# A change to a kernel

A Trainium2 kernel in Tile. Each change is traced through the code before it is run; then its result is given, and at the end why.

## The inputs

From the reference program:

~~~python
D_MODEL = 1024
BATCH = 1
SEQ = 512
DEPTH = 1
A_WIDTH = 256
A_GROUPS = 4
A_GDIM = A_WIDTH // A_GROUPS
CHUNK = 128
B_WIDTH = 256
POOL_WINDOWS = (2, 4, 8, 16)
B_GROUPS = len(POOL_WINDOWS)
B_GDIM = B_WIDTH // B_GROUPS
C_HEADS = 4
C_HEAD_DIM = 64
C_VDIM = 2 * C_HEAD_DIM
C_QK_WIDTH = C_HEADS * 2 * C_HEAD_DIM
C_V_WIDTH = C_HEADS * C_VDIM
Q_BLOCK = 128
N_BUCKETS = 32
MAX_EXACT = 16
MAX_DISTANCE = 128
IN_COLS = 2 * A_WIDTH + B_WIDTH + 2 * C_QK_WIDTH + C_V_WIDTH
N_BRANCH = 3
D_FF = 2816
CONV_WIDTH = 3
EPS = 1e-6
N_MIXERS = 3
ATTN_GROUPS = ((128, 1), (512, 4), (2048, 16))
ATTN_N_GROUPS = len(ATTN_GROUPS)
ATTN_HEADS_PER_GROUP = 8
ATTN_HEAD_DIM = 64
ATTN_BLOCK = 128
ATTN_GROUP_WIDTH = ATTN_HEADS_PER_GROUP * ATTN_HEAD_DIM
ATTN_IN_WIDTH = ATTN_N_GROUPS * 3 * ATTN_GROUP_WIDTH
CONV_CHANNELS = D_MODEL
CONV_WIDTH_2 = 31
HGRN_EXPAND = 128
HGRN_HEADS = D_MODEL // HGRN_EXPAND
HGRN_KEY_DIM = HGRN_HEADS * HGRN_EXPAND
HGRN_CHUNK = 64
FFN_HIDDEN = 2816
def setup_inputs(seed=0):
    out = dict(first_inputs(seed))
    for name, value in second_inputs(seed + 1).items():
        if name != "x":
            out[name + "_2"] = value
    return out
def setup_inputs(seed=0):
    import zlib
    import numpy as np
    out = dict(_drawn_inputs(seed))
    spreads = {}
    factors = {'b_gate': 8.0,
     'sgu_ln_g': 4.446,
     'sgu_ln_b': 8.0,
     'sgu_b': 3.424,
     'diff_lam': 7.683,
     'conv_b': 8.0,
     'mixer_norm_2': 8.0,
     'ffn_norm_2': 3.841,
     'attn_q_gain_2': 8.0,
     'attn_k_gain_2': 8.0,
     'ffn_conv_b_2': 3.982}
    for name, (base, spread) in spreads.items():
        noise = np.random.default_rng([zlib.crc32(name.encode()), seed]).standard_normal(out[name].shape)
        drawn = base * np.exp(spread * noise) if base else spread * noise
        out[name] = jnp.asarray(drawn.astype(out[name].dtype))
    for name, factor in factors.items():
        out[name] = (out[name] * factor).astype(out[name].dtype)
    return out
~~~

## The kernel

This version passes the check below. Parts that the changes do not touch are left out, as marked.

~~~python
import math
from contextlib import ExitStack
import numpy as np
import concourse.bass as bass
import concourse.tile as tile
from concourse import mybir
import concourse._compat as _compat
def _quiet(msg, *args, **kwargs):
    pass
_compat.warn_once_per_call_stack = _quiet
_compat.log.warn_once_per_call_stack = _quiet
try:
    bass.log.warn_once_per_call_stack = _quiet
except Exception:
    pass
F32 = mybir.dt.float32
F32R = mybir.dt.float32r
AF = mybir.ActivationFunctionType
OP = mybir.AluOpType
AX = mybir.AxisListType
PSUM = bass.MemoryType.PSUM
DRAM = bass.MemoryType.DRAM
S = 512
D = 1024
KT = 8
FT = 22
LA = 2
RAW = 4
WARM = 11
NSLOT = 53
NDUO = 12
BIG = 1e30
_COLS = {}
# ... lines 34 to 40 left out
NPRM = _n
def build(tc, a, dump=None, mark=lambda *x: None):
    nc = tc.nc
    te, ve, ac, po = nc.tensor, nc.vector, nc.scalar, nc.gpsimd
    ctx = ExitStack()
    with ctx:
        cp = ctx.enter_context(tc.tile_pool(name="cp", bufs=1))
        wp = ctx.enter_context(tc.tile_pool(name="wp", bufs=1))
        sp = ctx.enter_context(tc.tile_pool(name="sp", bufs=1))
        tp = ctx.enter_context(tc.tile_pool(name="tp", bufs=1))
        ps = ctx.enter_context(tc.tile_pool(name="ps", bufs=1, space=PSUM))
        dr = ctx.enter_context(tc.tile_pool(name="dr", bufs=1, space=DRAM))
        ctx.enter_context(tc.manual_schedule())
        def slot(name, dt=F32):
            return sp.tile([128, S], dt, name=name, tag="s", bufs=NSLOT)
        def duo(name, dt=F32R):
            t = sp.tile([128, 2, S], dt, name=name, tag="d", bufs=NDUO)
            return t
        def acc(name="acc"):
            return ps.tile([128, S], F32, name=name, tag="acc", bufs=4)
        def misc(name="ms"):
            return ps.tile([128, S], F32, name=name, tag="ms", bufs=4)
        def tiny(name, w):
            return tp.tile([128, w], F32, name=name, tag=f"t{w}", bufs=6 if w < 64 else 2)
        def f(t):
            return t.bitcast(F32)
        def mm(out, l, r, start, stop):
            te.matmul(out, l, r, start=start, stop=stop, skip_group_check=True)
        now = [0]
        early = {}
        def later(k, fn, *args):
            early.setdefault(now[0] + k, []).append((fn, args))
        def mm3(out, lh, ll, rh, rl, start, stop):
            mm(out, lh, rh, start, False)
            mm(out, lh, rl, False, False)
            mm(out, ll, rh, False, stop)
        def tt(out, x, y, op, eng=None):
            (eng or ve).tensor_tensor(out, x, y, op=op)
        def stt(out, x, s, y, o0, o1):
            ve.scalar_tensor_tensor(out, x, s, y, op0=o0, op1=o1)
        def split(src, name, n=S):
            hi = slot(name + "h", F32R)
            lo = slot(name + "l", F32R)
            ac.activation(hi[:, :n], src, AF.Copy)
            tt(lo[:, :n], src, f(hi)[:, :n], OP.subtract)
            return hi, lo
        def split_to(src, hi, lo):
            ac.activation(hi, src, AF.Copy)
            tt(lo, src, f(hi), OP.subtract)
        def D_(key, idx, t):
            if dump is not None and key in dump:
                nc.sync.dma_start(dump[key][idx], t)
        prm = cp.tile([128, NPRM], F32, name="prm")
        identf = cp.tile([128, 128], F32, name="identf")
        ones = cp.tile([128, 128], F32, name="ones")
        mh = cp.tile([128, 32], F32, name="mh")
        hb = cp.tile([128, 24], F32, name="hb")
        nlam = cp.tile([128, 8], F32, name="nlam")
        gsub = cp.tile([128, 1], F32, name="gsub")
        gg2 = cp.tile([128, 8], F32, name="gg2")
        gq = cp.tile([128, 3], F32, name="gq")
        def P(key, i=0, n=1):
            o, w = _COLS[key]
            assert i + n <= w
            return prm[:, o + i:o + i + n]
        units = []
        fills = {}
        label = {}
        def unit(src, n, fn, post=None, name=None, defer=0):
            if name is not None:
                label[name] = len(units)
            units.append((src, n, fn, post, defer))
        def at(u, fn, *args):
            fills.setdefault(u, []).append((fn, args))
        raws, hls = {}, {}
        def load(j):
            if j < len(units):
                src, n = units[j][:2]
                raws[j] = wp.tile([128, 1024], F32, name="wr", tag="wr", bufs=RAW)
                nc.sync.dma_start(raws[j][:, :n], src)
        def prep_hi(j):
            if j < len(units):
                n = units[j][1]
                hi = wp.tile([128, 1024], F32R, name="wh", tag="wh", bufs=LA + 2)
                ac.activation(hi[:, :n], raws[j][:, :n], AF.Copy)
                hls[j] = hi
        def prep_lo(j):
            if j < len(units):
                n = units[j][1]
                lo = wp.tile([128, 1024], F32R, name="wl", tag="wl", bufs=LA + 1)
                tt(lo[:, :n], raws.pop(j)[:, :n], f(hls[j])[:, :n], OP.subtract)
                hls[j] = (hls[j], lo)
        def fm(out, hl, j0, n, xh, xl, k0, start, stop):
            hi, lo = hl
            for k in range(n):
                c = slice((j0 + k) * 128, (j0 + k + 1) * 128)
                mm3(out, hi[:, c], lo[:, c], xh[k0 + k], xl[k0 + k],
                    start and k == 0, stop and k == n - 1)
        def tm_group(srcs, xhl, post, name, defer=0):
            st = {}
            for c in range(4):
# ... lines 142 to 155 left out
                unit(srcs[c], 1024, fn, (lambda: post(st["p"])) if c == 3 else None,
                     f"{name}{c}", defer)
        def compact(src, out):
            p = misc("cs")
            te.matmul(p, ones, src, start=True, stop=True)
            for b in range(4):
                t = tiny("dg", 128)
                ve.tensor_tensor_reduce(out=t, in0=p[:, 128 * b:128 * b + 128], in1=identf, scale=1.0,
                                        scalar=0.0, op0=OP.mult, op1=OP.add, accum_out=out[:, b:b + 1])
        def rpow(out, src, n):
            po.tensor_tensor(out, src, mh[:, :n], op=OP.pow)
        def bcast_rows(cols, name):
            p = misc(name + "p")
            for b in range(4):
                te.transpose(p[:, 128 * b:128 * b + 128], cols[:, b:b + 1].to_broadcast([128, 128]),
                             identf)
            return p
        def keep(p, name):
            t = slot(name)
            ac.activation(t, p, AF.Copy)
            return t
        X, XH, XL = {}, {}, {}
        R = {}
        ACC = {}
        def accumulate(key, sq, m, eng=None):
            if m == 0:
                ACC[key] = [sq]
            elif m < 7:
                n = slot(key + "acc")
                tt(n, ACC[key][0], sq, OP.add, eng or po)
                ACC[key] = [n]
            else:
                tt(sq, ACC[key][0], sq, OP.add)
                ACC[key] = [sq]
        def norm_in(m, src, g, key):
            XH[m] = slot("xh", F32R)
            XL[m] = slot("xl", F32R)
            ac.activation(XH[m], src, AF.Copy, scale=g)
            stt(XL[m], src, g, f(XH[m]), OP.mult, OP.subtract)
        def square(m, src, key, scale=1.0, eng=None):
            sq = slot("sq")
            ac.activation(sq, src, AF.Square, scale=scale)
            accumulate(key, sq, m, eng)
        def r_a(key, n, eps, rk):
            m = tiny("ms4", 4)
            compact(ACC.pop(key)[0], m)
            ve.tensor_scalar(m, m, 1.0 / n, eps, op0=OP.mult, op1=OP.add)
            R[rk] = cp.tile([128, 4], F32, name=rk)
            rpow(R[rk], m, 4)
        def r_b(rk):
            R[rk + "b"] = keep(bcast_rows(R[rk], rk), rk + "b")
        UV, GM = {}, {}
        def uv_post(p):
            for b in range(4):
                UV[b] = slot("uv")
                ac.activation(UV[b], p[b], AF.Gelu, scale=R["r1"][:, b:b + 1])
        lnrow = slot("lnrow")
        def gm_ln():
            st = tp.tile([128, 4, 6], F32, name="bst")
            mv = tp.tile([128, 4, 2], F32, name="bmv")
# ... lines 216 to 222 left out
            vs = []
            def s1():
                for b in range(4):
                    v = slot("vn")
                    ve.tensor_scalar(v[:, :256], UV[b][:, 256:512], mv[:, b, 0:1], rs[:, b:b + 1],
                                     op0=OP.subtract, op1=OP.mult)
                    tt(v[:, :256], v[:, :256], lnrow[:, :256], OP.mult, po)
                    tt(v[:, :256], v[:, :256], lnrow[:, 256:], OP.add, po)
                    vs.append(v)
                later(2, s2)
            def s2():
                GM["hi"] = [slot("vh", F32R) for _ in range(2)]
                GM["lo"] = [slot("vl", F32R) for _ in range(2)]
                for b in range(4):
                    for g in range(2):
                        c = slice(128 * b, 128 * b + 128)
                        split_to(vs[b][:, 128 * g:128 * g + 128], GM["hi"][g][:, c], GM["lo"][g][:, c])
            later(1, s1)
        wsT = {}
        def ws_prep():
            w = slot("ws")
            nc.gpsimd.dma_start(w, a["wsT"])
            m = slot("wsm")
            po.affine_select(m.rearrange("p (g t) -> p g t", g=4), w.rearrange("p (g t) -> p g t", g=4),
                             pattern=[[0, 4], [1, 128]], base=0, channel_multiplier=-1,
                             compare_op=OP.is_ge, fill=0.0)
            wsT["m"] = m
        def ws_split():
            wsT["h"], wsT["l"] = split(wsT["m"], "ws")
            pw["h"], pw["l"] = split(pw["w"][:, :256], "pw", 256)
        YA = {}
        def gm_mix():
            GM["y"] = []
            for gp in range(2):
                p = misc("gmx")
                hi = GM["hi"][gp].rearrange("p (c e d) -> p c e d", c=4, e=2)
                lo = GM["lo"][gp].rearrange("p (c e d) -> p c e d", c=4, e=2)
                y = slot("gy")
                for e in range(2):
                    g = 2 * gp + e
                    o = p[:, 256 * e:256 * e + 256].rearrange("p (c d) -> p c d", c=4)
                    l = slice(128 * g, 128 * g + 128)
                    mm3(o, wsT["h"][:, l], wsT["l"][:, l], hi[:, :, e, :], lo[:, :, e, :], True, True)
                yv = y.rearrange("p (c e d) -> p c e d", c=4, e=2)
                for e in range(2):
                    g = 2 * gp + e
                    for b in range(4):
                        stt(yv[:, b, e, :], p[:, 256 * e + 64 * b:256 * e + 64 * b + 64],
                            P("sgu_b", g), UV[b][:, 64 * g:64 * g + 64], OP.add, OP.mult)
                GM["y"].append(y)
        def gm_tr():
            for gp in range(2):
                p = misc("gtr")
                for b in range(4):
                    te.transpose(p[:, 128 * b:128 * b + 128], GM["y"][gp][:, 128 * b:128 * b + 128],
                                 identf)
                YA[gp] = split(p, "ya")
            GM.clear()
            UV.clear()
        VH = {}
        def v_post(p):
            for b in range(4):
                if b % 2 == 0:
                    dh, dl = duo("Vh"), duo("Vl")
                h, l = dh[:, b % 2, :], dl[:, b % 2, :]
                ac.activation(h, p[b], AF.Copy, scale=R["r1"][:, b:b + 1])
                stt(l, p[b], R["r1"][:, b:b + 1], f(h), OP.mult, OP.subtract)
                VH[b] = (h, l)
        Q, K = {}, {}
        def q_post(h, p):
            t = slot("qt")
            stt(t, p, -0.125, R["r1b"], OP.mult, OP.mult)
            Q[h] = split(t, "q")
        def k_post(h, p):
            t = slot("kt")
            tt(t, p, R["r1b"], OP.mult)
            K[h] = split(t, "k")
        ZB, YB, pw = {}, {}, {}
        def b_post(t, p):
            z = slot("zb")
            tt(z, p, R["r1b"], OP.mult)
            ZB[t] = z
        def pool_prep():
            w = slot("pw")
            ve.memset(w[:, :256], 0.0)
            for g in range(4):
                h = 64 * (g % 2)
                nc.gpsimd.dma_start(w[h:h + 64, 128 * (g // 2) + h:128 * (g // 2) + h + 64],
                                    a["pool_w"][g])
            pw["w"] = w
        def pool_win(t):
            z = ZB[t]
            prev, sh = z, 1
            win = slot("win")
            for lev in range(2 if t == 0 else 4):
                n = slot("wsum")
                tt(n[:, sh:], prev[:, sh:], prev[:, :S - sh], OP.add, po)
                po.tensor_copy(n[:, :sh], prev[:, :sh])
                w = 2 * sh
                for half in range(2):
                    if w == (2, 4, 8, 16)[2 * t + half]:
                        r = slice(64 * half, 64 * half + 64)
                        c = _COLS["cinv"][0] + 16 * t
                        po.tensor_scalar(win[r, 16:], n[r, 16:], 1.0 / w, None, op0=OP.mult)
                        tt(win[r, :16], n[r, :16], prm[r, c:c + 16], OP.mult, po)
                prev, sh = n, w
            d = slot("pd")
            tt(d, win, z, OP.subtract, po)
            ZB[t] = d
        def pool_split():
            for t in range(2):
                ZB[t] = split(ZB[t], "pd")
        def pool_mm():
            for t in range(2):
                p = misc("pl")
                c = slice(128 * t, 128 * t + 128)
                mm3(p, pw["h"][:, c], pw["l"][:, c], ZB[t][0], ZB[t][1], True, True)
                h, l = slot("ybh", F32R), slot("ybl", F32R)
                ac.activation(h, p, AF.Copy, scale=P("pool_scale", t))
                stt(l, p, P("pool_scale", t), f(h), OP.mult, OP.subtract)
                YB[t] = (h, l)
            ZB.clear()
        strip = {}
        def bias_load():
            oh, oh2 = slot("oh"), slot("oh2")
            rb = cp.tile([33, 4], F32, name="rb")
            nc.gpsimd.dma_start(oh[:33], a["oh"][:, :512])
            nc.gpsimd.dma_start(oh2[:33, :128], a["oh"][:, 512:])
            nc.gpsimd.dma_start(rb[:32], a["rel_bias"])
            ve.memset(rb[32:33], -BIG)
            strip["in"] = (oh, oh2, rb)
        def bias_prep():
# ... lines 355 to 358 left out
            bs = sp.tile([128, 2, S], F32, name="bs", tag="d", bufs=NDUO)
# ... lines 360 to 362 left out
            d = dr.tile([4, 128 * 641], F32, name="bd")
# ... lines 364 to 369 left out
        def lam_prep():
            t = slot("lt")
            for i in range(2):
                ve.tensor_tensor_reduce(out=t[:, :64], in0=lamrow[:, 128 * i:128 * i + 64],
                                        in1=lamrow[:, 128 * i + 64:128 * i + 128], scale=1.0,
                                        scalar=0.0, op0=OP.mult, op1=OP.add,
                                        accum_out=nlam[:, i:i + 1])
            ac.activation(nlam[:, 2:4], nlam[:, 0:2], AF.Exp)
            tt(nlam[:, 4:5], nlam[:, 3:4], nlam[:, 2:3], OP.subtract)
            ve.tensor_scalar(nlam[:, 5:6], nlam[:, 4:5], 0.2, None, op0=OP.subtract)
        AT, AA, OA = {}, {}, {}
        def da_scores(h, i):
            W = 128 * (i + 1)
            nm, s = tiny("nm", 2), tiny("s", 2)
            ts = []
            for c in range(2):
                p = misc("sc")
                r = slice(64 * c, 64 * c + 64)
                q = slice(128 * i, 128 * i + 128)
                mm3(p[:, :W], Q[h][0][r, q], Q[h][1][r, q], K[h][0][r, :W], K[h][1][r, :W], True, True)
                t = slot("st")
                ve.tensor_tensor_reduce(out=t[:, :W], in0=p[:, :W], in1=strip[h][:, 384 - 128 * i:],
                                        scale=1.0, scalar=BIG, op0=OP.add, op1=OP.min,
                                        accum_out=nm[:, c:c + 1])
                ac.activation(t[:, :W], t[:, :W], AF.Exp, bias=nm[:, c:c + 1], scale=-1.0,
                              accum_out=s[:, c:c + 1])
                ts.append(t)
            def s1():
                rs = tiny("rs", 4)
                ve.reciprocal(rs[:, :2], s)
                tt(rs[:, 2:3], rs[:, 1:2], nlam[:, 5:6], OP.mult)
                ac.activation(ts[1][:, :W], ts[1][:, :W], AF.Copy, scale=rs[:, 2:3])
                later(1, s2, rs)
            def s2(rs):
                A = slot("A")
                stt(A[:, :W], ts[0][:, :W], rs[:, 0:1], ts[1][:, :W], OP.mult, OP.add)
                AA[h, i] = A
            later(1, s1)
        def da_tr(h, j):
            p = misc("tr")
            n = 128 * (4 - j)
            for i in range(j, 4):
                te.transpose(p[:, 128 * (i - j):128 * (i - j) + 128], AA[h, i][:, 128 * j:128 * j + 128],
                             identf)
            AT[h, j] = split(p[:, :n], "aT", n)
        def da_pv(h):
            p = misc("pv")
            c = slice(128 * h, 128 * h + 128)
            for j in range(4):
                n = 128 * (4 - j)
                mm3(p[:, 128 * j:], VH[j][0][:, c], VH[j][1][:, c], AT[h, j][0][:, :n],
                    AT[h, j][1][:, :n], j == 0, j == 3)
            o, sq = slot("o"), slot("osq")
            ac.activation(o, p, AF.Copy)
            ac.activation(sq, o, AF.Square)
            OA[h] = (o, sq)
        def da_n1(h):
            m, r = tiny("om", 4), tiny("or", 4)
            compact(OA[h][1], m)
            ve.tensor_scalar(m, m, 1.0 / 128, 1e-5, op0=OP.mult, op1=OP.add)
            rpow(r, m, 4)
            OA[h] = (OA[h][0], r)
        YC = {}
        def da_n2(h):
            p = bcast_rows(OA[h][1], "ob")
            y = slot("oy")
            stt(y, OA[h][0], gsub[:, 0:1], p, OP.mult, OP.mult)
            YC[h] = split(y, "yc")
            del OA[h]
        G, MG = {}, {}
        MH, ML = {}, {}
        def gate_post(br, m, p):
            t = slot("gz")
            tt(t, p, R["r1b"], OP.mult)
            ac.activation(t, t, AF.Tanh, bias=hb[:, 8 * br + m:8 * br + m + 1], scale=0.5)
            G[br, m] = t
        def pab_post(m, pa, pb):
            ta = G.pop((0, m))
            tb = G.pop((1, m))
            stt(ta, ta, 1.0, pa, OP.add, OP.mult)
            stt(tb, tb, 1.0, pb, OP.add, OP.mult)
            tt(ta, ta, tb, OP.add, po)
            MG[m] = ta
        def pc_post(m, p):
            t = G.pop((2, m))
            stt(t, t, 1.0, p, OP.add, OP.mult)
            tt(t, t, MG[m], OP.add)
            if m % 2 == 0:
                MG["h"], MG["l"] = duo("mgh"), duo("mgl")
            MH[m], ML[m] = MG["h"][:, m % 2, :], MG["l"][:, m % 2, :]
            split_to(t, MH[m], ML[m])
        def xhl():
            return XH, XL
        def fm_unit(src, post, name, xs=xhl, defer=0):
            st = {}
            def fn(hl):
                st["p"] = acc()
                h, l = xs()
                fm(st["p"], hl, 0, 8, h, l, 0, True, True)
            unit(src, 1024, fn, lambda: post(st["p"]), name, defer)
        tm_group([a["w_uv"][c] for c in range(4)], xhl, uv_post, "uv")
        tm_group([a["w_v"][c] for c in range(4)], xhl, v_post, "v")
        for h in range(4):
            fm_unit(a["w_q"][h], lambda p, h=h: q_post(h, p), f"q{h}")
            fm_unit(a["w_k"][h], lambda p, h=h: k_post(h, p), f"k{h}")
            if h == 1:
                for t in range(2):
                    fm_unit(a["w_b"][t], lambda p, t=t: b_post(t, p), f"b{t}")
        for m2 in range(4):
            for m in (2 * m2, 2 * m2 + 1):
# ... lines 480 to 483 left out
            def fn(hl, m2=m2, st=st):
                for e in range(2):
                    pa, pb = acc(), acc()
                    st[e] = (pa, pb)
                    for t in range(2):
                        for y, p, o in ((YA, pa, 0), (YB, pb, 2)):
                            c = slice((4 * e + o + t) * 128, (4 * e + o + t + 1) * 128)
                            mm3(p, hl[0][:, c], hl[1][:, c], y[t][0], y[t][1], t == 0, t == 1)
            def post(m2=m2, st=st):
                for e in range(2):
                    pab_post(2 * m2 + e, *st[e])
# ... lines 495 to 499 left out
            def fn(hl, m2=m2, st=st):
                for e in range(2):
                    st[e] = acc()
                    for t in range(4):
                        c = slice((4 * e + t) * 128, (4 * e + t + 1) * 128)
                        mm3(st[e], hl[0][:, c], hl[1][:, c], YC[t][0], YC[t][1], t == 0, t == 3)
            def post(m2=m2, st=st):
                for e in range(2):
                    pc_post(2 * m2 + e, st[e])
            unit(a["w_pc"][m2], 1024, fn, post, f"pc{m2}")
        def reload_x(m):
            X[m] = slot("x")
            nc.sync.dma_start(X[m], a["xT"][128 * m:128 * m + 128, :])
        def wout_post(m, p):
            x1 = slot("x1")
            stt(x1, p, 0.5, X[m], OP.mult, OP.add)
            X[m] = x1
            D_("x1", slice(128 * m, 128 * m + 128), x1)
            norm_in(m, x1, P("ffn_g", m), "r2")
            square(m, x1, "r2")
        for m in range(8):
            fm_unit(a["w_o"][m], lambda p, m=m: wout_post(m, p), f"wo{m}", lambda: (MH, ML))
        GL, AH, AL = {}, {}, {}
        def conv0(z, name, cw, cb, j, n):
            c = slot(name)
            ac.activation(c, z, AF.Identity, scale=P(cw, 2 * n + j), bias=P(cb, j))
            return c
        def conv1(z, c, cw, j, n):
            stt(c[:, 1:], z[:, :S - 1], P(cw, n + j), c[:, 1:], OP.mult, OP.add)
            stt(c[:, 2:], z[:, :S - 2], P(cw, j), c[:, 2:], OP.mult, OP.add)
        def gate1_post(j, p):
            z = slot("z")
            tt(z, p, R["r2b"], OP.mult)
            c = conv0(z, "cv", "conv_w", "conv_b", j, 22)
            def s1():
                conv1(z, c, "conv_w", j, 22)
                ac.activation(c, c, AF.Gelu)
                g = slot("gl")
                tt(g, c, R["r2b"], OP.mult, po)
                GL[j] = g
            later(1, s1)
        def act_split(j, t):
            if j < NDUO:
                if j % 2 == 0:
                    GL["h"], GL["l"] = duo("ah"), duo("al")
                AH[j], AL[j] = GL["h"][:, j % 2, :], GL["l"][:, j % 2, :]
            else:
                AH[j], AL[j] = slot("ah", F32R), slot("al", F32R)
            split_to(t, AH[j], AL[j])
        def up1_post(j, p):
            t = slot("act")
            tt(t, p, GL.pop(j), OP.mult)
            later(1, act_split, j, t)
# ... lines 553 to 555 left out
        def down_units(w, post, name):
            for m in range(8):
                st = {}
                for pt, (k0, n) in enumerate(((0, 8), (8, 8), (16, 6))):
                    def fn(hl, pt=pt, k0=k0, n=n, st=st):
                        if pt == 0:
                            st["p"] = acc()
                        fm(st["p"], hl, 0, n, AH, AL, k0, pt == 0, pt == 2)
                    unit(w[m][:, 128 * k0:128 * (k0 + n)], 128 * n, fn,
                         (lambda m=m, st=st: post(m, st["p"])) if pt == 2 else None, f"{name}{m}_{pt}")
        def down1_post(m, p):
            x2 = slot("x2")
            tt(x2, p, X[m], OP.add)
            X[m] = x2
            norm_in(m, x2, gg2[:, m:m + 1], None)
            square(m, x2, "rf")
            square(m, x2, "rg", scale=P("final_g", m))
        down_units(a["w_dn1"], down1_post, "dn")
        st2 = cp.tile([128, 40], F32, name="st2")
        s2n = st2[:, 0:4]
        s2c = st2[:, 4:8]
        d2 = dr.tile([512, 1], F32, name="d2")
        def b2_stat():
# ... lines 579 to 582 left out
            rpow(rf, ma, 4)
            def s1():
                ve.tensor_scalar(mb, mb, 1.0 / D, None, op0=OP.mult)
                tt(mb, mb, rf, OP.mult)
                tt(mb, mb, rf, OP.mult)
                ve.tensor_scalar(mb, mb, 1e-6, None, op0=OP.add)
                rpow(r2, mb, 4)
                later(1, s2)
            def s2():
                tt(s2n, r2, rf, OP.mult)
                nc.sync.dma_start(d2.rearrange("(b p) o -> p b o", p=128), s2n[:, :, None])
                nc.sync.dma_start(s2c[:, :, None], d2.rearrange("(n c) o -> n c o", c=4))
            later(1, s1)
        def y_prep():
            R["rfb"] = keep(bcast_rows(st2[:, 8:12], "rf"), "rfb")
        def y_res(m):
            y = slot("y")
            stt(y, X[m], P("final_g", m), R["rfb"], OP.mult, OP.mult)
            X[m] = y
            D_("y", slice(128 * m, 128 * m + 128), y)
        CH, CL = {}, {}
        def perm(m):
            for src, dst, nm in ((XH, CH, "ch"), (XL, CL, "cl")):
                t = slot(nm, F32R)
                po.tensor_copy(t.rearrange("p (c n) -> p c n", c=4),
                               f(src[m]).rearrange("p (n c) -> p c n", c=4))
                dst[m] = t
        def chl():
            return CH, CL
        msk = cp.tile([128, 512], F32, name="msk")
        QK = {}
        def qk_norm(key, scale):
            def post(p):
                qs = []
                ss = tp.tile([128, 32], F32, name="ss", tag="ss", bufs=2)
                r = tp.tile([128, 32], F32, name="rr", tag="rr", bufs=2)
                for b in range(4):
                    c = slice(8 * b, 8 * b + 8)
                    q, sq = slot("qr"), slot("qs")
                    ac.activation(q, p[b], AF.Copy, scale=scale[:, b:b + 1])
                    ac.activation(sq, q, AF.Square)
                    ve.tensor_reduce(ss[:, c], sq.rearrange("p (h d) -> p h d", h=8), axis=AX.X, op=OP.add)
                    ve.tensor_scalar(ss[:, c], ss[:, c], 1.0 / 64, 1e-6, op0=OP.mult, op1=OP.add)
                    rpow(r[:, c], ss[:, c], 8)
                    qs.append(q)
                QK[key] = qs
                def s1():
                    for b in range(4):
                        q = qs[b].rearrange("p (h d) -> p h d", h=8)
                        tt(q, q, r[:, 8 * b:8 * b + 8, None].to_broadcast([128, 8, 64]), OP.mult)
                later(2, s1)
            return post
        QT, KTT = {}, {}
        BD, BDN = [], [0]
        def bd_prep():
            for i in range(4):
                BD.append((duo("bdh"), duo("bdl")))
                for t in BD[i]:
                    for e in range(2):
                        po.memset(f(t)[64 - 64 * e:128 - 64 * e, e, :], 0.0)
        def qk_tr(key, part, dst, dkey, gain):
            qs = QK[key]
            p = misc("qkt")
            for b in range(4):
                te.transpose(p[:, 128 * b:128 * b + 128], qs[b][:, 128 * part:128 * part + 128], identf)
            if dst is QT:
                h, l = slot("th", F32R), slot("tl", F32R)
                ac.activation(h, p, AF.Copy, scale=gain)
                stt(l, p, gain, f(h), OP.mult, OP.subtract)
            else:
                i = BDN[0]
                BDN[0] = (i + 1) % 4
                h, l = BD[i]
                for e in range(2):
                    r = slice(64 * e, 64 * e + 64)
                    ac.activation(h[r, e, :], p[r], AF.Copy)
                    tt(l[r, e, :], p[r], f(h)[r, e, :], OP.subtract)
            dst[dkey] = (h, l)
        V2 = {}
        def v2_post(key, scale):
            def post(p):
                for b in range(4):
                    h, l = slot("v2h", F32R), slot("v2l", F32R)
                    ac.activation(h, p[b], AF.Copy, scale=scale[:, b:b + 1])
                    stt(l, p[b], scale[:, b:b + 1], f(h), OP.mult, OP.subtract)
                    V2[key, b] = (h, l)
            return post
        nst = cp.tile([128, 4, 2, 8], F32, name="nst")
        cst_ = cp.tile([128, 4, 2, 8], F32, name="cst_")
        dst_ = dr.tile([512, 16], F32, name="dst_")
        NP, NT = {}, {}
        def n_scores(pr, i):
            W = 256 if i else 128
            k0 = 128 * (i - 1) if i else 0
            p = misc("ns")
            t = slot("nt")
# ... lines 679 to 681 left out
            kh, kl = KTT[0, pr]
            mm3(p.rearrange("p (e k) -> p e k", e=2)[:, :, :W], qh[:, q], ql[:, q], kh[:, :, k], kl[:, :, k],
                True, True)
            for e in range(2):
                h = 2 * pr + e
                c = slice(256 * e, 256 * e + W)
                ve.tensor_tensor_reduce(out=t[:, c], in0=p[:, c], in1=msk[:, 256 - W:256],
                                        scale=1.0, scalar=BIG, op0=OP.add, op1=OP.min,
                                        accum_out=nst[:, i, 0, h:h + 1])
                ac.activation(t[:, c], t[:, c], AF.Exp, bias=nst[:, i, 0, h:h + 1], scale=-1.0,
                              accum_out=nst[:, i, 1, h:h + 1])
            NP[pr, i] = t
        def n_tr(pr, j):
            p = misc("ntr")
            nq = 2 if j < 3 else 1
            for qi in range(nq):
                i = j + qi
                for e in range(2):
                    c0 = 256 * e + (128 if (i and not qi) else 0)
                    te.transpose(p[:, 256 * qi + 128 * e:256 * qi + 128 * e + 128],
                                 NP[pr, i][:, c0:c0 + 128], identf)
            NT[pr, j] = split(p[:, :256 * nq], "nT", 256 * nq)
        UN = {}
        def n_pv(pr):
            ps_ = [misc("nu"), misc("nu")]
            c = slice(128 * pr, 128 * pr + 128)
            for i in range(4):
                o = ps_[i // 2][:, 256 * (i % 2):256 * (i % 2) + 256]
                js = [(i, 0)] + ([(i - 1, 1)] if i else [])
                for n, (j, qi) in enumerate(js):
                    q = slice(256 * qi, 256 * qi + 256)
                    vh, vl = V2[0, j]
                    mm3(o, vh[:, c], vl[:, c], NT[pr, j][0][:, q], NT[pr, j][1][:, q], n == 0,
                        n == len(js) - 1)
            u = slot("un")
            for e in range(2):
                r = slice(64 * e, 64 * e + 64)
                for z in range(2):
                    ac.activation(u[r, 256 * z:256 * z + 256].rearrange("p (i q) -> p i q", i=2),
                                  ps_[z][r].rearrange("p (i e q) -> p i e q", i=2, e=2)[:, :, e, :],
                                  AF.Copy)
            UN[pr] = u
        def n_stats(pp):
            h = slice(4 * pp, 4 * pp + 4)
            d = dst_.rearrange("(i p) (s h) -> p i s h", p=128, s=2)
            e = dst_.rearrange("(n c) (s h) -> n c s h", c=4, s=2)
            for s in range(2):
                nc.sync.dma_start(d[:, :, s, h], nst[:, :, s, h])
            for s in range(2):
                nc.sync.dma_start(cst_[:, :, s, h], e[:, :, s, h])
        CP, CT, FB = {}, {}, {}
        def c_scores(pr, b):
            p = misc("cs")
            t = slot("ct")
            q = slice(128 * b, 128 * b + 128)
            for g in range(2):
                qh, ql = QT[1 + g, pr]
                kh, kl = KTT[1 + g, pr]
                mm3(p.rearrange("p (e g k) -> p e g k", e=2, g=2)[:, :, g, :], qh[:, q], ql[:, q],
                    kh[:, :, q], kl[:, :, q], True, True)
            w = tiny("cw", 16)
            nm, M, e_, s_, r_ = (w[:, 2 * i:2 * i + 2] for i in range(5))
            hs = slice(2 * pr, 2 * pr + 2)
            for e in range(2):
                c = slice(256 * e, 256 * e + 256)
                ve.tensor_tensor_reduce(out=t[:, c], in0=p[:, c], in1=msk[:, 256:512], scale=1.0,
                                        scalar=BIG, op0=OP.add, op1=OP.min, accum_out=nm[:, e:e + 1])
            tt(M, nm, cst_[:, b, 0, hs], OP.min)
            tt(e_, M, cst_[:, b, 0, hs], OP.subtract)
            ac.activation(e_, e_, AF.Exp)
            for e in range(2):
                c = slice(256 * e, 256 * e + 256)
                ac.activation(t[:, c], t[:, c], AF.Exp, bias=M[:, e:e + 1], scale=-1.0,
                              accum_out=s_[:, e:e + 1])
            def s1():
                tt(r_, e_, cst_[:, b, 1, hs], OP.mult)
                tt(r_, r_, s_, OP.add)
                ve.reciprocal(s_, r_)
                if b == 0:
                    FB[pr] = slot("fb")
                tt(e_, e_, s_, OP.mult)
                for e in range(2):
                    c = slice(256 * e, 256 * e + 256)
                    po.tensor_scalar(t[:, c], t[:, c], s_[:, e:e + 1], None, op0=OP.mult)
                po.tensor_copy(FB[pr].rearrange("p (b e d) -> p b e d", b=4, e=2)[:, b],
                               e_[:, :, None].to_broadcast([128, 2, 64]))
                CP[pr, b] = t
            later(1, s1)
        def c_tr(pr, b):
            p = misc("ctr")
            for g in range(2):
                for e in range(2):
                    te.transpose(p[:, 256 * g + 128 * e:256 * g + 128 * e + 128],
                                 CP[pr, b][:, 256 * e + 128 * g:256 * e + 128 * g + 128], identf)
            CT[pr, b] = split(p, "cT")
            del CP[pr, b]
        OH, OL = {}, {}
        def c_f(pr):
            fp = misc("fbp")
            for b in range(4):
                te.transpose(fp[:, 128 * b:128 * b + 128], FB[pr][:, 128 * b:128 * b + 128], identf)
            u = UN[pr]
            tt(u.rearrange("p (n c) -> p n c", c=4), u.rearrange("p (n c) -> p n c", c=4),
               fp.rearrange("p (c n) -> p n c", c=4), OP.mult)
# ... lines 786 to 810 left out
            def cpost(p, half=half):
                v2_post(("c", half), s2c)(p)
                for b in range(4):
                    V2["c", half, b] = V2.pop((("c", half), b))
            tm_group([a["w_vc"][half][c] for c in range(4)], chl, cpost, f"vc{half}_")
        def wo2_post(m):
            D_("x3", slice(128 * m, 128 * m + 128), X[m])
            norm_in(m, X[m], P("ffn2_g", m), "r3")
            square(m, X[m], "r3")
        def wo2_part(m, p):
            tt(X[m], p, X[m], OP.add)
# ... lines 822 to 824 left out
                def fn(hl, part=part, st=st):
                    st["p"] = [acc() for _ in range(4)]
                    order = [(kk, m) for m in range(4) for kk in range(2)]
                    for kk, m in order:
                        pr = 2 * part + kk
                        c = slice((4 * kk + m) * 128, (4 * kk + m + 1) * 128)
                        mm3(st["p"][m], hl[0][:, c], hl[1][:, c], OH[pr], OL[pr], kk == 0, kk == 1)
                def post(m4=m4, part=part, st=st):
                    for m in range(4):
                        wo2_part(4 * m4 + m, st["p"][m])
                        if part and m:
                            wo2_post(4 * m4 + m - 1)
                    if part:
                        wo2_post(4 * m4 + 3)
                unit(a["w_o2"][2 * m4 + part], 1024, fn, post, f"wo2_{m4}{part}")
        ZG = {}
        def gate2_post(j, p):
            z = slot("z2")
            tt(z, p, R["r3b"], OP.mult)
            c = conv0(z, "cv2", "cw2", "cb2", j, 44)
            def s1():
                conv1(z, c, "cw2", j, 44)
                ac.activation(c, c, AF.Silu)
                ZG[j] = c
            later(1, s1)
        def up2_post(j, p):
            z = slot("z3")
            tt(z, p, R["r3b"], OP.mult)
            c = conv0(z, "cv3", "cw2", "cb2", 22 + j, 44)
            def s1():
                conv1(z, c, "cw2", 22 + j, 44)
                t = slot("act2")
                tt(t, c, ZG.pop(j), OP.mult, po)
                later(1, act_split, j, t)
            later(1, s1)
        for j in range(FT):
            fm_unit(a["w_up2"][j], lambda p, j=j: gate2_post(j, p), f"vg{j}", defer=2 if j == 0 else int(j == 1))
            fm_unit(a["w_up2"][22 + j], lambda p, j=j: up2_post(j, p), f"vu{j}", defer=2 if j == 0 else int(j == 1))
        def down2_post(m, p):
            o = slot("out")
            tt(o, p, X[m], OP.add)
            nc.sync.dma_start(a["out"][128 * m:128 * m + 128, :], o)
        down_units(a["w_dn2"], down2_post, "en")
        L = label
        at(L["uv2"], r_a, "r1", D, 1e-6, "r1")
        at(L["v0"], r_b, "r1")
        at(L["v2"], bias_prep)
        at(L["v0"], gm_ln)
        at(L["v0"], ws_split)
        at(L["v1"], lam_prep)
        at(L["q0"] + 1, gm_mix)
        at(L["q0"] + 3, gm_tr)
        for t in range(2):
            at(L["b1"], pool_win, t)
        at(L["b1"] + 4, pool_split)
        at(L["b1"] + 6, pool_mm)
        u = L["k0"] + 1
        for h in range(4):
            base = u + 4 * h
            for i in range(4):
                at(base + i, da_scores, h, i)
            for j in range(4):
                at(base + 6 + j, da_tr, h, j)
            at(base + 11, da_pv, h)
            at(base + 12, da_n1, h)
            at(base + 14, da_n2, h)
        for m in range(8):
            at(L["g2_0"] + m, reload_x, m)
        at(L["ug0"], r_a, "r2", D, 1e-6, "r2")
        at(L["uu0"], r_b, "r2")
        at(L["n0_0"], b2_stat)
        at(L["n0_2"], y_prep)
        at(L["n0_3"], bd_prep)
        for m in range(8):
            at(L["n0_3"] + 1 + m // 2, y_res, m)
            at(L["n0_0"] + m, perm, m)
        for g in range(2):
            u = L[f"n{g}_3"]
            for e in range(2):
                pr = 2 * g + e
                at(u + 2 + e, qk_tr, ("n", g), 2 * e, QT, (0, pr), gq[:, 0:1])
                at(u + 2 + e, qk_tr, ("n", g), 2 * e + 1, KTT, (0, pr), None)
                for i in range(4):
                    at(u + 3 + e + i // 2, n_scores, pr, i)
                for j in range(4):
                    at(u + 6 + e, n_tr, pr, j)
                at(u + 7 + e, n_pv, pr)
            at(u + 6, n_stats, g)
        for g in range(4):
            u = L[f"c{g}_3"]
            last = g == 3
            for i, (dst, kind) in enumerate(((QT, 0), (KTT, 0), (QT, 1), (KTT, 1))):
                gain = gq[:, 1 + kind:2 + kind] if dst is QT else None
                at(u + 2 + (0 if last else 1 + i // 2), qk_tr, ("c", g), i, dst, (1 + kind, g), gain)
            for b in range(4):
                at(u + 3 if last else u + 5 + b // 2, c_scores, g, b)
                at(u + 5 if last else u + 7 + b // 2, c_tr, g, b)
            at(u + 5 if last else u + 9, c_f, g)
        at(L["c0_3"] + 10, c_pv, 0)
        at(L["c1_3"] + 10, c_pv, 1)
        at(L["wo2_00"], c_pv, 2)
        at(L["wo2_00"], c_pv, 3)
        at(L["vg0"], r_a, "r3", D, 1e-6, "r3")
        at(L["vu0"], r_b, "r3")
        warm = misc("warm")
        g0 = cp.tile([128, 8], F32, name="g0")
        ve.memset(ones, 1.0)
        ac.activation(hb[:, :1], ones[:, :1], AF.Copy)
        raws[0] = wp.tile([128, 1024], F32, name="wr", tag="wr", bufs=RAW)
        for m in range(8):
# ... lines 935 to 939 left out
        for m in range(1, 8):
            eng = nc.gpsimd if m % 2 else nc.scalar
            eng.dma_start(X[m], a["xT"][128 * m:128 * m + 128, :])
        for j in range(1, RAW):
# ... lines 944 to 948 left out
        wh0 = wp.tile([128, 1024], F32R, name="wh", tag="wh", bufs=LA + 2)
        wl0 = wp.tile([128, 1024], F32R, name="wl", tag="wl", bufs=LA + 1)
        hls[0] = (wh0, wl0)
        for h in range(2):
            c = slice(512 * h, 512 * h + 512)
            split_to(raws[0][:, c], wh0[:, c], wl0[:, c])
            norm_in(h, X[h], g0[:, h:h + 1], "r1")
        raws.pop(0)
# ... lines 957 to 980 left out
        for u_, (src, n, fn, post, defer) in enumerate(units):
# ... lines 982 to 1002 left out
def _pack_fm(w):
    k, n = w.shape
    return np.ascontiguousarray(w.reshape(k // 128, 128, n // 128, 128).transpose(2, 1, 0, 3)
                                ).reshape(n // 128, 128, k)
def _pack_tm(w):
    assert w.shape == (1024, 512)
    return np.ascontiguousarray(w.reshape(4, 2, 128, 512).transpose(0, 2, 1, 3)).reshape(4, 128, 1024)
def _cols(v):
    return np.asarray(v).reshape(-1, 128).T
def _layout(inp):
    i = {k: np.asarray(v) for k, v in inp.items()}
    w = i["w_in"][0]
    A = {}
# ... lines 1016 to 1030 left out
    W = i["attn_w_in_2"][0].reshape(1024, 3, 3, 4, 128)
# ... lines 1032 to 1049 left out
    prm = np.zeros((128, NPRM), np.float32)
    def put(key, v):
        o, n = _COLS[key]
        assert v.shape == (128, n), (key, v.shape)
        prm[:, o:o + n] = v
# ... lines 1055 to 1094 left out
def kernel(**inputs):
# ... lines 1096 to 1100 left out
    aps = {k[3:]: nc.dram_tensor(k, v.shape, mybir.dt.from_np(v.dtype), kind="ExternalInput").ap()
           for k, v in arrays.items()}
    aps["out"] = nc.dram_tensor("out_0_dram", (D, S), F32, kind="ExternalOutput").ap()
# ... lines 1104 to 1108 left out
~~~

## The check

Each version is built for the chip and then run in the instruction-level simulator with its race detector on. The run must end, and the outputs must be finite and agree with the reference within bounds. A version can fail by a data race, a semaphore race, a deadlock, NaN or inf, wrong values, a read of memory that it has not written, or a refusal by the build. The simulator fills memory that was never written with NaN and refuses most reads of bytes that still belong to an earlier tile. Tile gives a tile its slot at its first write; tiles of one tag take their slots in the order in which the code first writes them, while other ready work may be reordered; a deadlock over slots is found when the kernel is built. The race detector takes semaphore waits and drains, with what follows from them, as order. Queue order serves between TensorE's matmuls and transposes, except in the row-tile case below; on another engine it does not order a compute instruction's write after an earlier compute instruction's read, whatever the distance. It also counts as data races, when nothing orders them, two engines on one PSUM bank and 32-partition quadrant, reads included; two matmuls from different row tiles of one tiling mode into one bank and quadrant; and two Pool instructions in which different Q7 cores both read or both write the same 16 partitions, the cores being counted from each operand's start partition. A wait on an engine's compute instruction covers its earlier compute instructions. Most reads of SBUF or PSUM bytes last written under another tensor's name are refused, padding included.

## Change 1, to the kernel above

~~~diff
--- before.py
+++ after.py
@@ -87,6 +87,12 @@
         def split_to(src, hi, lo):
             ac.activation(hi, src, AF.Copy)
             tt(lo, src, f(hi), OP.subtract)
+        def split2(src, name, n=S):
+            hi = slot(name + "h", F32R)
+            lo = slot(name + "l", F32R)
+            ac.activation(hi[:, :n], src, AF.Copy)
+            later(1, tt, lo[:, :n], src, f(hi)[:, :n], OP.subtract)
+            return hi, lo
         def D_(key, idx, t):
             if dump is not None and key in dump:
                 nc.sync.dma_start(dump[key][idx], t)
@@ -276,7 +282,7 @@
                 for b in range(4):
                     te.transpose(p[:, 128 * b:128 * b + 128], GM["y"][gp][:, 128 * b:128 * b + 128],
                                  identf)
-                YA[gp] = split(p, "ya")
+                YA[gp] = split2(p, "ya")
             GM.clear()
             UV.clear()
         VH = {}
@@ -331,7 +337,7 @@
             ZB[t] = d
         def pool_split():
             for t in range(2):
-                ZB[t] = split(ZB[t], "pd")
+                ZB[t] = split2(ZB[t], "pd")
         def pool_mm():
             for t in range(2):
                 p = misc("pl")
@@ -391,9 +397,12 @@
                 ve.tensor_tensor_reduce(out=t[:, :W], in0=p[:, :W], in1=strip[h][:, 384 - 128 * i:],
                                         scale=1.0, scalar=BIG, op0=OP.add, op1=OP.min,
                                         accum_out=nm[:, c:c + 1])
-                ac.activation(t[:, :W], t[:, :W], AF.Exp, bias=nm[:, c:c + 1], scale=-1.0,
-                              accum_out=s[:, c:c + 1])
                 ts.append(t)
+            def s0():
+                for c in range(2):
+                    ac.activation(ts[c][:, :W], ts[c][:, :W], AF.Exp, bias=nm[:, c:c + 1], scale=-1.0,
+                                  accum_out=s[:, c:c + 1])
+                later(1, s1)
             def s1():
                 rs = tiny("rs", 4)
                 ve.reciprocal(rs[:, :2], s)
@@ -404,14 +413,14 @@
                 A = slot("A")
                 stt(A[:, :W], ts[0][:, :W], rs[:, 0:1], ts[1][:, :W], OP.mult, OP.add)
                 AA[h, i] = A
-            later(1, s1)
+            later(1, s0)
         def da_tr(h, j):
             p = misc("tr")
             n = 128 * (4 - j)
             for i in range(j, 4):
                 te.transpose(p[:, 128 * (i - j):128 * (i - j) + 128], AA[h, i][:, 128 * j:128 * j + 128],
                              identf)
-            AT[h, j] = split(p[:, :n], "aT", n)
+            AT[h, j] = split2(p[:, :n], "aT", n)
         def da_pv(h):
             p = misc("pv")
             c = slice(128 * h, 128 * h + 128)
@@ -434,14 +443,14 @@
             p = bcast_rows(OA[h][1], "ob")
             y = slot("oy")
             stt(y, OA[h][0], gsub[:, 0:1], p, OP.mult, OP.mult)
-            YC[h] = split(y, "yc")
+            YC[h] = split2(y, "yc")
             del OA[h]
         G, MG = {}, {}
         MH, ML = {}, {}
         def gate_post(br, m, p):
             t = slot("gz")
             tt(t, p, R["r1b"], OP.mult)
-            ac.activation(t, t, AF.Tanh, bias=hb[:, 8 * br + m:8 * br + m + 1], scale=0.5)
+            later(1, ac.activation, t, t, AF.Tanh, hb[:, 8 * br + m:8 * br + m + 1], 0.5)
             G[br, m] = t
         def pab_post(m, pa, pb):
             ta = G.pop((0, m))
@@ -630,7 +639,10 @@
                     for b in range(4):
                         q = qs[b].rearrange("p (h d) -> p h d", h=8)
                         tt(q, q, r[:, 8 * b:8 * b + 8, None].to_broadcast([128, 8, 64]), OP.mult)
-                later(2, s1)
+                if key == ("c", 3):
+                    at(now[0] + 1, s1)
+                else:
+                    later(2, s1)
             return post
         QT, KTT = {}, {}
         BD, BDN = [], [0]
@@ -648,7 +660,7 @@
             if dst is QT:
                 h, l = slot("th", F32R), slot("tl", F32R)
                 ac.activation(h, p, AF.Copy, scale=gain)
-                stt(l, p, gain, f(h), OP.mult, OP.subtract)
+                later(1, stt, l, p, gain, f(h), OP.mult, OP.subtract)
             else:
                 i = BDN[0]
                 BDN[0] = (i + 1) % 4
@@ -656,7 +668,7 @@
                 for e in range(2):
                     r = slice(64 * e, 64 * e + 64)
                     ac.activation(h[r, e, :], p[r], AF.Copy)
-                    tt(l[r, e, :], p[r], f(h)[r, e, :], OP.subtract)
+                    later(1, tt, l[r, e, :], p[r], f(h)[r, e, :], OP.subtract)
             dst[dkey] = (h, l)
         V2 = {}
         def v2_post(key, scale):
@@ -688,8 +700,8 @@
                 ve.tensor_tensor_reduce(out=t[:, c], in0=p[:, c], in1=msk[:, 256 - W:256],
                                         scale=1.0, scalar=BIG, op0=OP.add, op1=OP.min,
                                         accum_out=nst[:, i, 0, h:h + 1])
-                ac.activation(t[:, c], t[:, c], AF.Exp, bias=nst[:, i, 0, h:h + 1], scale=-1.0,
-                              accum_out=nst[:, i, 1, h:h + 1])
+                later(1, lambda t, c, h: ac.activation(t[:, c], t[:, c], AF.Exp, bias=nst[:, i, 0, h:h + 1],
+                                                       scale=-1.0, accum_out=nst[:, i, 1, h:h + 1]), t, c, h)
             NP[pr, i] = t
         def n_tr(pr, j):
             p = misc("ntr")
@@ -700,7 +712,7 @@
                     c0 = 256 * e + (128 if (i and not qi) else 0)
                     te.transpose(p[:, 256 * qi + 128 * e:256 * qi + 128 * e + 128],
                                  NP[pr, i][:, c0:c0 + 128], identf)
-            NT[pr, j] = split(p[:, :256 * nq], "nT", 256 * nq)
+            NT[pr, j] = split2(p[:, :256 * nq], "nT", 256 * nq)
         UN = {}
         def n_pv(pr):
             ps_ = [misc("nu"), misc("nu")]
@@ -739,7 +751,7 @@
                 kh, kl = KTT[1 + g, pr]
                 mm3(p.rearrange("p (e g k) -> p e g k", e=2, g=2)[:, :, g, :], qh[:, q], ql[:, q],
                     kh[:, :, q], kl[:, :, q], True, True)
-            w = tiny("cw", 16)
+            w = tp.tile([128, 16], F32, name="cw", tag="cw", bufs=10)
             nm, M, e_, s_, r_ = (w[:, 2 * i:2 * i + 2] for i in range(5))
             hs = slice(2 * pr, 2 * pr + 2)
             for e in range(2):
@@ -748,11 +760,14 @@
                                         scalar=BIG, op0=OP.add, op1=OP.min, accum_out=nm[:, e:e + 1])
             tt(M, nm, cst_[:, b, 0, hs], OP.min)
             tt(e_, M, cst_[:, b, 0, hs], OP.subtract)
-            ac.activation(e_, e_, AF.Exp)
-            for e in range(2):
-                c = slice(256 * e, 256 * e + 256)
-                ac.activation(t[:, c], t[:, c], AF.Exp, bias=M[:, e:e + 1], scale=-1.0,
-                              accum_out=s_[:, e:e + 1])
+            last = pr == 3
+            def s0():
+                ac.activation(e_, e_, AF.Exp)
+                for e in range(2):
+                    c = slice(256 * e, 256 * e + 256)
+                    ac.activation(t[:, c], t[:, c], AF.Exp, bias=M[:, e:e + 1], scale=-1.0,
+                                  accum_out=s_[:, e:e + 1])
+                later(1, s1)
             def s1():
                 tt(r_, e_, cst_[:, b, 1, hs], OP.mult)
                 tt(r_, r_, s_, OP.add)
@@ -762,11 +777,16 @@
                 tt(e_, e_, s_, OP.mult)
                 for e in range(2):
                     c = slice(256 * e, 256 * e + 256)
-                    po.tensor_scalar(t[:, c], t[:, c], s_[:, e:e + 1], None, op0=OP.mult)
+                    if not last:
+                        po.tensor_scalar(t[:, c], t[:, c], s_[:, e:e + 1], None, op0=OP.mult)
+                    elif e:
+                        ve.tensor_scalar(t[:, c], t[:, c], s_[:, e:e + 1], None, op0=OP.mult)
+                    else:
+                        ac.activation(t[:, c], t[:, c], AF.Copy, scale=s_[:, e:e + 1])
                 po.tensor_copy(FB[pr].rearrange("p (b e d) -> p b e d", b=4, e=2)[:, b],
                                e_[:, :, None].to_broadcast([128, 2, 64]))
                 CP[pr, b] = t
-            later(1, s1)
+            later(1, s0)
         def c_tr(pr, b):
             p = misc("ctr")
             for g in range(2):
@@ -877,17 +897,17 @@
         for t in range(2):
             at(L["b1"], pool_win, t)
         at(L["b1"] + 4, pool_split)
-        at(L["b1"] + 6, pool_mm)
+        at(L["b1"] + 7, pool_mm)
         u = L["k0"] + 1
         for h in range(4):
             base = u + 4 * h
             for i in range(4):
                 at(base + i, da_scores, h, i)
             for j in range(4):
-                at(base + 6 + j, da_tr, h, j)
-            at(base + 11, da_pv, h)
-            at(base + 12, da_n1, h)
-            at(base + 14, da_n2, h)
+                at(base + 7 + j, da_tr, h, j)
+            at(base + 12, da_pv, h)
+            at(base + 13, da_n1, h)
+            at(base + 15, da_n2, h)
         for m in range(8):
             at(L["g2_0"] + m, reload_x, m)
         at(L["ug0"], r_a, "r2", D, 1e-6, "r2")
@@ -912,14 +932,13 @@
             at(u + 6, n_stats, g)
         for g in range(4):
             u = L[f"c{g}_3"]
-            last = g == 3
             for i, (dst, kind) in enumerate(((QT, 0), (KTT, 0), (QT, 1), (KTT, 1))):
                 gain = gq[:, 1 + kind:2 + kind] if dst is QT else None
-                at(u + 2 + (0 if last else 1 + i // 2), qk_tr, ("c", g), i, dst, (1 + kind, g), gain)
+                at(u + (3 + i // 2, 3 + i // 2, 2 + i // 2, 2)[g], qk_tr, ("c", g), i, dst, (1 + kind, g), gain)
             for b in range(4):
-                at(u + 3 if last else u + 5 + b // 2, c_scores, g, b)
-                at(u + 5 if last else u + 7 + b // 2, c_tr, g, b)
-            at(u + 5 if last else u + 9, c_f, g)
+                at(u + (5 + b // 2, 5 + b // 2, 4 + b // 2, 3)[g], c_scores, g, b)
+                at(u + (7 + b // 2, 7 + b // 2, 6 + b // 2 * 2, 5)[g], c_tr, g, b)
+            at(u + (9, 9, 8, 5)[g], c_f, g)
         at(L["c0_3"] + 10, c_pv, 0)
         at(L["c1_3"] + 10, c_pv, 1)
         at(L["wo2_00"], c_pv, 2)
~~~

### Trace

**Step 1. Hunks in order.**
1. `split2`: hi on ScalarE at once, the VectorE subtract through `later(1, tt, ...)`. Tag `s`; the source stays live one unit longer.
2. `gm_tr`: `YA` through `split2`, two `ms` PSUM tiles held.
3. `pool_split`: `split2` from SBUF.
4. `da_scores`: the Exp moves into `s0`, then `s1`, `s2`. Tags `t2`, `s`.
5. `da_tr`: `split2`, one `ms` tile held.
6. `da_n2`: `split2` from `y`.
7. `gate_post`: Tanh deferred, with positional arguments.
8. `qk_norm`: for `("c", 3)`, `at(now[0] + 1, s1)`.
9. `qk_tr`: lo parts deferred, `ms` held.
10. `n_scores`: Exp deferred, including the write of `nst[..., 1, ...]`.
11. `n_tr`: `split2`, `ms` held.
12. `c_scores`: tag `cw` with 10 buffers, a new `s0`, and scaling for pair 3 split over ScalarE and VectorE.
13. Fill offsets: `pool_mm` +7, `da_tr` +7, `da_pv` +12, `da_n1` +13, `da_n2` +15, and the `c` table.

**Step 2. Does deferred work run before the fills of its unit?** The loop body is left out. The printed old code fixes it: for `c3`, the post calls `later(2, s1)` and `qk_tr` is filled at `u + 2`. Normalised `q` must precede the transpose, so a post runs with `now = u` and the `early` list runs ahead of the fills. The steps below use that order.

**Step 3. Attention chain, h = 0.** With q0 at unit 0, the order is q0, k0, q1, k1, b0, b1, q2, k2, q3, k3, so `u = 2`. For i = 3, scores run at 5, `s0` at 6, `s1` at 7, and `s2` at 8 sets `AA[0,3]`. `da_tr(0,0)` is at 2+7 = 9. `da_tr(0,3)` at 12 has its lo at 13; `da_pv` is at 14, after the early list of 13. `da_n1` at 15 and `da_n2` at 17 give a YC lo at 18. For h = 3 the base is 14: the last lo of `YC[3]` falls at 30. The visible loops give ten q/k/b units, then four gates and one `pab` unit per `m2` if the hidden lines hold just those, so `g2_0` is near 30 and `pc0` near 32. The lo precedes its reader.

**Step 4. Tag `t2`.** `nm` is first written at k and read by the Exp at k+1; `s` is first written at k+1 and read at k+2. At most two `nm` and two `s` are live, four of six. `s0` writes both columns of `s` before `ve.reciprocal(rs[:, :2], s)`.

**Step 5. Pool path.** `b1` is unit 5. `pool_split` is at 9, the lo at 10, `pool_mm` at 12. The first `pab` unit is about 14, so `YB` is ready. `ZB.clear()` runs at 12, after the deferred call has already taken its operands.

**Step 6. Tanh.** `later(1, ac.activation, t, t, AF.Tanh, hb[...], 0.5)` passes bias and scale by position; the Trainium skill's ScalarE page writes only the formula (`func(scale * in + bias)`), and the builder's argument order is not settled by it. The printed Exp calls that give both, and the old Tanh call, name `bias` before `scale`. A gate at v−1 gets its Tanh in the early list of v, before a `pab` post at v pops `G`.

**Step 7. Group `n`.** `qk_tr` at u+2+e, K lo at u+3+e in the early list, then `n_scores` reads `kl`. For e = 1, i = 3: scores u+5, Exp u+6, and `n_stats` is a fill of u+6, later in the same unit. Every `nst` column is therefore written before the DMA. `n_tr` for pair 0 at u+6 follows its last Exp at u+5; pair 1 at u+7 follows u+6. The lambda binds t, c and h by argument, and `i` and `t` are function-local, so no loop variable leaks. `n_pv` is one unit after its `n_tr`, behind the lo.

**Step 8. Group `c`.** Scores at s, `s0` s+1, `s1` s+2.
- g = 0, 1: scores 5, 6; `s1` 7, 8; `c_tr` 7, 8; `c_f` 9.
- g = 2: `qk_tr` 2, 3; scores 4, 5; `s1` 6, 7; `c_tr` 6 and 8 (`6 + b // 2 * 2`); `c_f` 8.
- g = 3: `qk_tr` 2; scores 3; `s1` 5; `c_tr` 5; `c_f` 5, registered after `c_tr`.

`CP[pr, b]` is set by the early list in the unit of `c_tr`, or for g = 2, b = 2, 3 one unit before it. For c3, the normalising `s1` is a fill of u+1, before `qk_tr` at u+2. `FB[3]` is allocated at b = 0, first in the list.

**Step 9. Operands of the new scaling.** `ac.activation(..., AF.Copy, scale=s_[:, e:e + 1])` is a per-partition scale, and `ve.tensor_scalar` takes the same kind of pointer; the Trainium skill's ScalarE page allows scale as a `[128,1]` pointer. The halves are disjoint columns of one SBUF tile. `cw` lives three units; pairs 2 and 3 need at most eight of ten.

**Step 10. PSUM `ms`, four slots: can holding exhaust them?** `n_tr` runs four times in one unit, and `later` holds all four tiles until the next unit. In the unit u+7, `n_pv` comes first in registration, its two tiles are read by ScalarE at once, then four `n_tr` hold all slots. c3's `qk_tr` ×4 at u+2 likewise holds exactly four, with c2's `c_tr` registered ahead.

If c0 directly follows n1, c0's u+3 equals n1's u+7: two `qk_tr` tiles come as fifth and sixth. Their transposes need a slot freed by the VectorE subtracts of `n_tr`, which stand first in the next early list. Those need only the ScalarE hi parts, issued before the `qk_tr` activations. TensorE waits, VectorE runs on, the slot returns. A cycle would need something that those subtracts wait for and that itself depends on the blocked transposes, for instance a `prep_lo` behind a later `prep_hi`. The order of the preparations and the unit order are left out, so this stays open.

**Step 11. Tag `s`, 53 slots.** The extra unit adds one pair of `st` tiles and small one-unit holds. Around unit 12 the printed demand is already about the limit in the old code (16 for `XH`/`XL`, Q/K of two heads, `YA`, `YB`, `AT`, `AA`), and a naive sum passes 53 there too, so the sum overcounts: a ScalarE write that lacks a slot waits while TensorE goes on to the `da_pv` that frees eight. The slack narrows; no cycle follows from printed lines.

**Step 12. Reuse of `BD`.** Four pairs rotate: n0 0,1; n1 2,3; c0 0,1; c1 2,3; c2 0,1; c3 2,3. Each lo write comes one unit after its hi; the next writer of the same pair is many units away, and Tile orders it behind the earlier matmul reads.

**Step 13. Weighing.** Data dependencies hold at every traced unit, with the early list running first. The one possible fault is a slot deadlock on `ms` or `s`, possible but not shown. The riskiest new access is the deferred PSUM read in `n_tr`, closed by its place at the head of the next early list. The forecast is a pass, with deadlock as the alternative.

Verdict before the run: it passes the check (chance of passing: 66 in 100).

### Result

The version deadlocked.

~~~text
DeadlockException: Deadlock detected!
Tile wr_1469 (needed by I-1470, InstDMACopy from kernel.py::126) is waiting for a slot of tag 'wr' (without tag= or offset=, a tile's tag is its name) of pool 'wp' (bufs=4); all of that tag's slots are held by wr_1188, wr_1264, wr_1328, wr_1391.
Tile st_1428 (needed by I-1429, InstCustomDveAnt from kernel.py::397) is waiting for a slot of tag 's' of pool 'sp' (bufs=53); all of that tag's slots are held by A_1253, A_1318, A_1381, aTh_1207, aTh_1272, aTh_1335, aTh_1413, aTl_1208, aTl_1273, aTl_1336, gz_1266, gz_1330, gz_1393, kh_1074, kh_1192, kl_1075, kl_1193, qh_1015, qh_1133, ql_1016, ql_1134, r1b_421, st_1281, st_1287, st_1344, st_1350, st_1422, strip_540, strip_542, xh_138, xh_144, xh_148, xh_152, xh_160, xh_164, xh_168, xh_172, xl_139, xl_145, xl_149, xl_153, xl_161, xl_165, xl_169, xl_173, yah_807, yah_815, yal_808, yal_816, ybh_ [cut]
Tile sc_1489 (needed by I-1490, InstMatmult from kernel.py::68) is waiting for a slot of tag 'ms' of pool 'ps' (bufs=4); all of that tag's slots are held by sc_1424, sc_1483, tr_1411, tr_1473.
If the tiles on a line above must be live at the same time, raise bufs= for their tag or give some of them another tag.
  line 1123, in kernel: with _tile.TileContext(nc) as tc:
~~~

## Trying a fix

VectorE's second `st` of `da_scores(2, 2)`, unit 12, finds no slot of tag `s`. The printed list is cut at `ybh_`; two `ybh` and two `ybl` would complete 53. Holding each `st` pair three units leaves five there, beside seven `aT`, three `A` and three `gz`. `tr_1411` awaits its deferred subtract, `tr_1473` and both `sc` their readers, so `ms` is full and `sc_1489` stops TensorE at unit 13. `da_pv(0)`, moved to unit 14 by `base + 12`, would free eight slots. `wr_1469` only waits behind this. A repair can consume `AT` earlier. `AA[h, 3]` exists in the early list of `base + 6`, so offsets 6 and 10 suffice; `pool_mm` can use 11, and `A` can reuse `ts[0]`. Raising `NSLOT` would spend SBUF whose total is unprinted.

~~~diff
--- before.py
+++ after.py
@@ -411,6 +411,6 @@
                 later(1, s2, rs)
             def s2(rs):
-                A = slot("A")
-                stt(A[:, :W], ts[0][:, :W], rs[:, 0:1], ts[1][:, :W], OP.mult, OP.add)
+                A = ts[0]
+                stt(A[:, :W], A[:, :W], rs[:, 0:1], ts[1][:, :W], OP.mult, OP.add)
                 AA[h, i] = A
             later(1, s0)
@@ -898,5 +898,5 @@
             at(L["b1"], pool_win, t)
         at(L["b1"] + 4, pool_split)
-        at(L["b1"] + 7, pool_mm)
+        at(L["b1"] + 6, pool_mm)
         u = L["k0"] + 1
         for h in range(4):
@@ -905,8 +905,8 @@
                 at(base + i, da_scores, h, i)
             for j in range(4):
-                at(base + 7 + j, da_tr, h, j)
-            at(base + 12, da_pv, h)
-            at(base + 13, da_n1, h)
-            at(base + 15, da_n2, h)
+                at(base + 6 + j, da_tr, h, j)
+            at(base + 10, da_pv, h)
+            at(base + 11, da_n1, h)
+            at(base + 13, da_n2, h)
         for m in range(8):
             at(L["g2_0"] + m, reload_x, m)
~~~

The recount reaches exactly 53 at the end of unit 11. In unit 12 the in-place result frees one slot, the last `aTl` takes it, and TensorE can reach `da_pv(0)` even while `gz` waits, which frees eight. Every deferred subtract still precedes its reader. The margin at unit 11 is nil, and the count assumes the likely gate order. The `ms` overlap between `n_tr` and c0's `qk_tr`, which step 10 left open, may still show. Chance of passing: 62 in 100.

The patched version deadlocked.

~~~text
DeadlockException: Deadlock detected!
Tile wr_7089 (needed by I-7090, InstDMACopy from kernel.py::126) is waiting for a slot of tag 'wr' (without tag= or offset=, a tile's tag is its name) of pool 'wp' (bufs=4); all of that tag's slots are held by wr_6749, wr_6801, wr_6869, wr_6979.
Tile qkt_6929 (needed by I-6930, InstMatmult from kernel.py::659) is waiting for a slot of tag 'ms' of pool 'ps' (bufs=4); all of that tag's slots are held by ntr_6899, ntr_6907, ntr_6915, ntr_6923.
If the tiles on a line above must be live at the same time, raise bufs= for their tag or give some of them another tag.
  line 1123, in kernel: with _tile.TileContext(nc) as tc:
~~~

### A second try, on top of the first

The first fault is gone: tag `s` no longer appears, and the build reaches the `n` attention. The hidden second fault is the one step 10 left open. `ntr_6899`, `ntr_6907`, `ntr_6915` and `ntr_6923` are one pair's four `n_tr` tiles; `split2` postpones their subtracts to the next unit, so they fill `ms`, and `qkt_6929` in `qk_tr` cannot start. VectorE likely stands before those subtracts at work fed by the blocked queues, such as a `prep_lo`; that order is left out. `wr_7089` waits behind. The repair must release each tile within its unit, so `n_tr` returns to `split`; no offset is safe against unseen units. The same slip stands at c3: four `qk_tr` tiles held at `u + 2`, perhaps with `c_pv` behind. Its last two should release at once.

~~~diff
--- before.py
+++ after.py
@@ -655,4 +655,9 @@
         def qk_tr(key, part, dst, dkey, gain):
             qs = QK[key]
+            def lag(fn, *args):
+                if dkey == (2, 3):
+                    fn(*args)
+                else:
+                    later(1, fn, *args)
             p = misc("qkt")
             for b in range(4):
@@ -661,5 +666,5 @@
                 h, l = slot("th", F32R), slot("tl", F32R)
                 ac.activation(h, p, AF.Copy, scale=gain)
-                later(1, stt, l, p, gain, f(h), OP.mult, OP.subtract)
+                lag(stt, l, p, gain, f(h), OP.mult, OP.subtract)
             else:
                 i = BDN[0]
@@ -669,5 +674,5 @@
                     r = slice(64 * e, 64 * e + 64)
                     ac.activation(h[r, e, :], p[r], AF.Copy)
-                    later(1, tt, l[r, e, :], p[r], f(h)[r, e, :], OP.subtract)
+                    lag(tt, l[r, e, :], p[r], f(h)[r, e, :], OP.subtract)
             dst[dkey] = (h, l)
         V2 = {}
@@ -713,5 +718,5 @@
                     te.transpose(p[:, 256 * qi + 128 * e:256 * qi + 128 * e + 128],
                                  NP[pr, i][:, c0:c0 + 128], identf)
-            NT[pr, j] = split2(p[:, :256 * nq], "nT", 256 * nq)
+            NT[pr, j] = split(p[:, :256 * nq], "nT", 256 * nq)
         UN = {}
         def n_pv(pr):
~~~

At most two `ms` tiles now cross from one unit to the next at each traced place, so two stay free for `n_pv`, `n_scores` or `c_pv`. Operand values are unchanged, and each immediate subtract follows its own ScalarE copy. What remains open is the left-out unit order, the body of `c_pv`, tag `s` in the later phases, and faults that only the simulator reaches, among them the positional bias and scale of the deferred Tanh. Chance of passing: 73 in 100.

The patched version passed the check.

The run confirms the two patches together; none of the hunks was tested alone, and the patched version was not run on a chip. They cure the fault for the check. `n_tr` and c3's last two `qk_tr` give up the deferral. `da_tr` and `pool_mm` are back at the offsets they had before the change, while `da_pv`, `da_n1` and `da_n2` now stand one unit earlier than they did before it. The second try's "must release each tile within its unit" was too strict: the patched version still carries up to two `qk_tr` tiles into the next unit, and only holds that left no slot were shortened. The `prep_lo` order and the c3 hold beside `c_pv` were guesses at left-out lines. No further printed place is shown to need mending.

## Why change 1 failed

Two rules decide, both from the check's text and the messages: a tile takes its slot at its first write, in code order, and a cycle over slots stops the build. For tag `s`, the immediate Exp had held each `st` pair one unit less, and `da_pv` had stood one unit nearer, so TensorE could reach it and free its eight slots before `ms` was full. That the demand itself stayed within 53 is not shown.

For the second fault, `ms` has four slots, and a PSUM tile keeps its slot until its last reader is done. Plain `split` had put that reader in the tile's own unit, so four `n_tr` tiles could pass in turn before `qk_tr` asked for a slot. The cycle closes over tag `s`: each deferred subtract is the first write of its `lo`, in code order behind `qk_tr`'s first write of `th`, which needs the blocked transposes.

On a chip. The build stops while the instructions are being ordered, so no program exists and nothing reaches a chip.

The trace in hindsight. Step 11 went wrong. It said a naive sum passes 53 and dismissed this as overcounting: "a ScalarE write that lacks a slot waits while TensorE goes on to the `da_pv`". The first writer of `st` is VectorE's `ve.tensor_tensor_reduce(out=t[:, :W], ...)`, and `da_tr` and two `misc("sc")` per unit stand before `da_pv` and share four `ms` slots. Its list also omitted `gz`, `r1b` and `strip`, and it added one `st` pair without the unit's delay of `da_pv`.

Step 10 asked about `ms` only in the `n` and `c` phases, not for `da_tr` beside `da_scores`. Its claim that the subtracts of `n_tr` "need only the ScalarE hi parts" is false: `lo` in `split2` takes its own `s` slot at that late first write. The second message names no wait for tag `s`, but that first write also comes in code order behind the first write of `th`, of the same tag, and so behind the blocked transposes. Its open case was a real fault: the second run deadlocked with four `ntr` tiles held and `qkt` waiting. Step 10's "VectorE runs on, the slot returns" did not hold. Step 13 should have weighed the case more heavily, and it was wrong to call the deferred read in `n_tr` "closed by its place at the head of the next early list".

To carry over. When a change defers the reader of a PSUM tile or lengthens a chain of slot tiles, count every tag at the tightest unit. Then follow which queue blocks first and whether the instruction that frees slots stands behind it or behind a full PSUM tag. A hold that fills a tag completely leaves nothing for the next fill of the same unit, which then waits. It becomes a deadlock when the release in turn depends on what waits.
